# A change to a kernel

A Trainium2 kernel in Tile. Each change is traced through the code before it is run; then its result is given, and at the end why.

## The inputs

From the reference program:

~~~python
D_MODEL = 2048
BATCH = 1
SEQ = 256
DEPTH = 2
N_MEM = 256
GRID_W = 64
HEAD_DIM = 128
MIX_WIDTH = D_MODEL
MEM_HEADS = 4
MEM_WIDTH = MEM_HEADS * HEAD_DIM
TOK_WIDTH = MIX_WIDTH - MEM_WIDTH
CHUNK = 128
A_GROUPS = TOK_WIDTH // HEAD_DIM
A_GROUP_DIM = HEAD_DIM
Q_HEADS = TOK_WIDTH // HEAD_DIM
KV_HEADS = 4
Q_PER_KV = Q_HEADS // KV_HEADS
KV_WIDTH = KV_HEADS * HEAD_DIM
Q_BLOCK = 128
ROPE_THETA = 10000.0
ROPE_PAIRS = HEAD_DIM // 4
D_FF = ((8 * D_MODEL // 3 + 255) // 256) * 256
N_MIXERS = 2
N_A = (DEPTH + 1) // 2
N_B = DEPTH // 2
EPS = 1e-6
kernel_name = "hybrid_gmlp_axial_gqa_memory_encoder"
_drawn_inputs = setup_inputs
def setup_inputs(seed: int = 0) -> dict:
    key = jax.random.key(seed)
    ks = jax.random.split(key, 20)
    f32 = jnp.float32
    def nrm(k, shape, fan_in):
        return jax.random.normal(k, shape, f32) * (fan_in ** -0.5)
    def gain(k, shape):
        return 1.0 + 0.02 * jax.random.normal(k, shape, f32)
    return {
        "x": jax.random.normal(ks[0], (BATCH, SEQ, D_MODEL), f32),
        "mem": jax.random.normal(ks[1], (BATCH, N_MEM, D_MODEL), f32),
        "g_mix": gain(ks[2], (DEPTH, D_MODEL)),
        "g_ffn": gain(ks[3], (DEPTH, D_MODEL)),
        "w_in_a": nrm(ks[4], (N_A, D_MODEL, 2 * TOK_WIDTH + MEM_WIDTH), D_MODEL),
        "g_v_a": gain(ks[5], (N_A, TOK_WIDTH)),
        "w_spatial": nrm(ks[6], (N_A, A_GROUPS, CHUNK, CHUNK), CHUNK),
        "b_spatial": 0.02 * jax.random.normal(ks[7], (N_A, A_GROUPS, CHUNK), f32),
        "w_in_b": nrm(ks[8], (N_B, D_MODEL, TOK_WIDTH + 2 * KV_WIDTH + MEM_WIDTH), D_MODEL),
        "g_q_b": gain(ks[9], (N_B, HEAD_DIM)),
        "g_k_b": gain(ks[10], (N_B, HEAD_DIM)),
        "g_mem": gain(ks[11], (DEPTH, D_MODEL)),
        "w_mem_kv": nrm(ks[12], (DEPTH, D_MODEL, 2 * MEM_WIDTH), D_MODEL),
        "g_mq": gain(ks[13], (DEPTH, HEAD_DIM)),
        "g_mk": gain(ks[14], (DEPTH, HEAD_DIM)),
        "w_out": nrm(ks[15], (DEPTH, MIX_WIDTH, D_MODEL), MIX_WIDTH),
        "w_gate_up": nrm(ks[16], (DEPTH, D_MODEL, 2 * D_FF), D_MODEL),
        "w_down": nrm(ks[17], (DEPTH, D_FF, D_MODEL), D_FF),
    }
def setup_inputs(seed=0):
    import zlib
    import numpy as np
    out = dict(_drawn_inputs(seed))
    spreads = {}
    factors = {'g_mix': 3.162,
     'g_ffn': 3.025,
     'g_v_a': 4.681,
     'b_spatial': 4.845,
     'g_q_b': 8.0,
     'g_k_b': 8.0,
     'g_mem': 8.0,
     'g_mq': 8.0,
     'g_mk': 8.0}
    for name, (base, spread) in spreads.items():
        noise = np.random.default_rng([zlib.crc32(name.encode()), seed]).standard_normal(out[name].shape)
        drawn = base * np.exp(spread * noise) if base else spread * noise
        out[name] = __import__('jax').numpy.asarray(drawn.astype(out[name].dtype))
    for name, factor in factors.items():
        out[name] = (out[name] * factor).astype(out[name].dtype)
    return out
~~~

## The kernel

This version passes the check below.

~~~python
from contextlib import ExitStack
import numpy as np
import concourse.bass as bass
import concourse.tile as tile
from concourse import mybir
from concourse.masks import make_identity
from concourse._compat import with_exitstack
F32 = mybir.dt.float32
F32R = mybir.dt.float32r
U16 = mybir.dt.uint16
AF = mybir.ActivationFunctionType
ALU = mybir.AluOpType
AX = mybir.AxisListType
P = 128
D = 2048
S = 256
DEPTH = 2
HD = 128
TOK = 1536
MEMW = 512
DFF = 5632
GRID_W = 64
ROPE_THETA = 10000.0
EPS = 1e-6
NB = 512
NT = S // P
KD = D // P
KC2 = 2
KC4 = 4
MIX_TILES = 36
FFN_TILES = 26
W_TILES = 3
RAW_TILES = 4
KC3 = 3
COLUMNS = ("mix", "ffn", "mem")
class Parts:
    def __init__(self):
        self.ap, self.whole = {}, {}
    def put(self, kc, t, hi, lo):
        self.ap[kc, t] = (hi, lo)
    def get(self, kc, t):
        return self.ap[kc, t]
@with_exitstack
def encoder(ctx: ExitStack, tc: tile.TileContext, x, x_t, mem, mem_t, columns, w_in_a, g_v_a, spatial_t, w_in_b,
            g_q_b, g_k_b, w_mem_kv, g_mq, g_mk, w_out, w_gate_up, w_down, rope_c, rope_s, out):
    nc = tc.nc
    PS = bass.MemoryType.PSUM
    const = ctx.enter_context(tc.tile_pool(name="const", bufs=1))
    xp = ctx.enter_context(tc.tile_pool(name="xp", bufs=1))
    hp = ctx.enter_context(tc.tile_pool(name="hp", bufs=16))
    wp = ctx.enter_context(tc.tile_pool(name="wp", bufs=W_TILES))
    kp = ctx.enter_context(tc.tile_pool(name="kp", bufs=2))
    sp = ctx.enter_context(tc.tile_pool(name="sp", bufs=4))
    psa = ctx.enter_context(tc.tile_pool(name="psa", bufs=4, space=PS))
    room = {}
    uid = [0]
    def nm(s):
        uid[0] += 1
        return f"{s}_{uid[0]}"
    def big(dt=F32, shape=None):
        return room["p"].tile(shape or [P, NB], dt, tag="a", name=nm("a"))
    def small(n, long=False):
        return sp.tile([P, n], F32, tag=f"{'r' if long else 's'}{n}", name=nm(f"s{n}"), bufs=8 if long else 6)
    def open_rooms(scope, name, tiles, banks):
        room["p"] = scope.enter_context(tc.tile_pool(name=name, bufs=tiles, reuse_waits="tile"))
        room["m"] = scope.enter_context(tc.tile_pool(name=f"ps_{name}", bufs=4 // banks, space=PS))
        room["banks"] = banks
    def banks2():
        return room["m"].tile([P, 2, NB], F32, tag="m", name=nm("m"))
    def misc():
        if room["banks"] == 2:
            return banks2()[:, 0]
        return room["m"].tile([P, NB], F32, tag="m", name=nm("m"))
    def v4(a):
        return a.rearrange("p (c n) -> p c n", n=P)
    def bcast4(col):
        return col.unsqueeze(2).to_broadcast([P, 4, P])
    junk = kp.tile([P, 2 * P], F32, name="junk", bufs=1)
    clock = [0]
    queue = []
    def later(delay, fn):
        queue.append((clock[0] + delay, len(queue), fn))
    def tick():
        clock[0] += 1
        run_due(clock[0])
    def run_due(until):
        while True:
            due = sorted(q for q in queue if q is not None and q[0] <= until)
            if not due:
                return
            queue[due[0][1]] = None
            due[0][2]()
    def flush():
        run_due(1 << 30)
    ident = const.tile([P, P], F32, name="ident")
    make_identity(nc, ident)
    mhalf = const.tile([P, 8], F32, name="mhalf")
    nc.gpsimd.memset(mhalf, -0.5)
    X2 = [[xp.tile([P, 2, NB], F32, name=f"x_{t}_{i}") for i in range(2)] for t in range(NT)]
    X = [[X2[t][j // 2][:, j % 2] for j in range(4)] for t in range(NT)]
    def load_x(t, j):
        nc.sync.dma_start(X[t][j], x[0, t * P:(t + 1) * P, j * NB:(j + 1) * NB])
    cols = const.tile([P, len(COLUMNS) * 32 + 12], F32, name="cols")
    bcol = cols[:, len(COLUMNS) * 32:]
    def gslice(kind, l):
        at = 32 * COLUMNS.index(kind) + 16 * l
        return cols[:, at:at + 16]
    ghead, rope_t = {}, {}
    def held(tile, behind):
        nc.gpsimd.tensor_scalar(tile, behind, 1.0, 0.0, ALU.mult, ALU.add)
    def load_tables(l, behind=None):
        names = [(f"mq{l}", g_mq[l], True), (f"mk{l}", g_mk[l], False)]
        if l:
            names += [("q", g_q_b[0], True), ("k", g_k_b[0], False)]
            r = big()
            for i, (key, src) in enumerate((("c", rope_c), ("s", rope_s))):
                rope_t[key] = v4(r)[:, NT * i:NT * i + NT]
                nc.gpsimd.dma_start(rope_t[key], src.rearrange("(t p) d -> p t d", p=P))
        t = big()
        for i, (key, src, query) in enumerate(names):
            ghead[key] = t[:, i * P:(i + 1) * P]
            if behind is not None:
                held(ghead[key][:, :1], behind)
            nc.gpsimd.dma_start(ghead[key], src.partition_broadcast(P))
            if query:
                nc.gpsimd.tensor_scalar(ghead[key], ghead[key], HD ** -0.5, 0.0, ALU.mult, ALU.add)
    def rsqrt_mean(ss, n, width, r=None):
        m = small(n)
        nc.gpsimd.tensor_scalar(m, ss, 1.0 / width, EPS, ALU.mult, ALU.add)
        if r is None:
            r = small(n, long=True)
        nc.gpsimd.tensor_tensor(r, m, mhalf[:, :n], ALU.pow)
        return r
    def split(src, shape):
        hi = big(F32R, shape)
        lo = big(F32R, shape)
        nc.scalar.copy(hi, src)
        nc.vector.tensor_tensor(lo, src, hi.bitcast(F32), ALU.subtract)
        return hi, lo
    def matmul3(out, a, b, start, stop):
        nc.tensor.matmul(out, lhsT=a[0], rhs=b[0], start=start, stop=False)
        nc.tensor.matmul(out, lhsT=a[1], rhs=b[0], start=False, stop=False)
        nc.tensor.matmul(out, lhsT=a[0], rhs=b[1], start=False, stop=stop)
    def transpose4(src, dst):
        for c in range(4):
            nc.tensor.transpose(dst[:, c * P:(c + 1) * P], src[:, c * P:(c + 1) * P], ident)
    def turned(src, ticks, then, over=False):
        a, b = big(F32, [P, 4, P]), big(F32, [P, 4, P])
        planes, back = [i.bitcast(U16).rearrange("p c n -> p (c n)") for i in (a, b)]
        nc.scalar.copy(planes.rearrange("p (h n) -> p h n", h=2), src.bitcast(U16).rearrange("p (n h) -> p h n", h=2))
        nc.scalar.dma_start_transpose(back.rearrange("p (c n) -> p c n", n=P), planes)
        def finish():
            words = src.rearrange("p (c n) -> p c n", c=4) if over else a
            halves = (src.bitcast(U16) if over else planes).rearrange("p (n h) -> p n h", h=2)
            nc.scalar.copy(halves, back.rearrange("p (h n) -> p n h", h=2))
            then(words)
        later(ticks, finish)
    def square_sum(src, out):
        for i in range(2):
            nc.scalar.activation(junk, src[:, 2 * P * i:2 * P * (i + 1)], AF.Square, accum_out=out[:, i:i + 1])
    def norm_piece(src, t, j, g, parts, keep):
        tp = misc()
        transpose4(src, tp)
        gained(tp, t, j, g, parts, keep)
        return tp
    def kept(dt, shape):
        return hp.tile(shape, dt, tag="h", name=nm("h"))
    def gained(tp, t, j, g, parts, keep):
        hi = keep(F32R, [P, 4, P])
        lo = keep(F32R, [P, 4, P])
        for c in range(4):
            gc = g[:, 4 * j + c:4 * j + c + 1]
            nc.scalar.activation(hi[:, c, :], v4(tp)[:, c, :], AF.Copy, scale=gc)
            nc.vector.scalar_tensor_tensor(lo[:, c, :], v4(tp)[:, c, :], gc, hi[:, c, :].bitcast(F32), ALU.mult,
                                           ALU.subtract)
            parts.put(4 * j + c, t, hi[:, c, :], lo[:, c, :])
        parts.whole[j, t] = hi, lo
    def gained_pair(src, i, g, parts, keep):
        hi = keep(F32R, [P, 2, S])
        lo = keep(F32R, [P, 2, S])
        for c in range(2):
            gc = g[:, 2 * i + c:2 * i + c + 1]
            nc.scalar.activation(hi[:, c], src[:, c], AF.Copy, scale=gc)
            nc.vector.scalar_tensor_tensor(lo[:, c], src[:, c], gc, hi[:, c].bitcast(F32), ALU.mult, ALU.subtract)
            for t in range(NT):
                ts = slice(t * P, (t + 1) * P)
                parts.put(2 * i + c, t, hi[:, c, ts], lo[:, c, ts])
    class Norm:
        def __init__(self):
            self.ss = [small(8, long=True) for _ in range(NT)]
        def add(self, src, t, j):
            square_sum(src, self.ss[t][:, 2 * j:2 * j + 2])
        def finish(self, out=(None, None)):
            self.r = []
            for t in range(NT):
                tot = small(1)
                nc.vector.tensor_reduce(tot, self.ss[t], AX.X, ALU.add)
                self.r.append(rsqrt_mean(tot, 1, D, out[t]))
    def halves(raw, n, step=KC4):
        hi = wp.tile([P, KC4, NB], F32R, tag="whi", name=nm("whi"))[:, :n]
        lo = wp.tile([P, KC4, NB], F32R, tag="wlo", name=nm("wlo"))[:, :n]
        for c in range(0, n, step):
            cut = slice(c, min(c + step, n))
            nc.scalar.copy(hi[:, cut], raw[:, cut])
            nc.vector.tensor_tensor(lo[:, cut], raw[:, cut], hi[:, cut].bitcast(F32), ALU.subtract)
        return [(hi[:, c, :], lo[:, c, :]) for c in range(n)]
    class Linear:
        def __init__(self, parts, w, n0, nk=KD):
            self.parts, self.w, self.n0, self.left, self.first, self.raw = parts, w, n0, nk, True, {}
            self.acc = [psa.tile([P, NB], F32, tag="acc", name=nm("acc")) for _ in range(NT)]
        def fetch(self, k0, n, cuts=None, engine=nc.sync):
            if k0 not in self.raw:
                self.raw[k0] = wp.tile([P, KC4, NB], F32, tag="raw", name=nm("raw"), bufs=RAW_TILES)
            for c, m in cuts or [(0, n)]:
                src = self.w[(k0 + c) * P:(k0 + c + m) * P, self.n0:self.n0 + NB]
                engine.dma_start(self.raw[k0][:, c:c + m], src.rearrange("(c p) n -> p c n", p=P))
        def run(self, units, step=KC2):
            for k0, n in units:
                if k0 not in self.raw:
                    self.fetch(k0, n)
                raw = self.raw.pop(k0)
                parts = halves(raw[:, :n], n, step)
                for s in range(0, n, KC2):
                    m = min(KC2, n - s)
                    self.left -= m
                    for t in range(NT):
                        for c in range(m):
                            matmul3(self.acc[t], self.parts.get(k0 + s + c, t), parts[s + c],
                                    self.first and c == 0, self.left == 0 and c == m - 1)
                    self.first = False
                    tick()
            return self.acc
    kd = [(k, KC4) for k in range(0, KD, KC4)]
    def linear(parts, w, n0, units=kd, nk=KD):
        return Linear(parts, w, n0, nk).run(units)
    def activation_sums(a0, a1, apart=False):
        if apart:
            q = room["p"].tile([P, KC3, NB], F32, tag="T", name=nm("T"), bufs=2)[:, 0].rearrange("p (c n) -> p c n", n=P)
        else:
            q = big(F32, [P, 4, P])
        nc.vector.tensor_tensor(q[:, 0], a1[:, 0], a1[:, 1], ALU.subtract)
        nc.vector.tensor_tensor(q[:, 2], a1[:, 0], a0[:, 0], ALU.subtract)
        nc.vector.tensor_tensor(q[:, 1], a0[:, 0], q[:, 0], ALU.subtract)
        nc.vector.tensor_tensor(q[:, 3], a0[:, 1], q[:, 1], ALU.subtract)
        if apart:
            hi, lo = [kp.tile([P, 4, P], F32R, tag="sg", name=nm("sg"), bufs=2) for _ in range(2)]
            nc.scalar.copy(hi, q)
            nc.vector.tensor_tensor(lo, q, hi.bitcast(F32), ALU.subtract)
        else:
            hi, lo = split(q, [P, 4, P])
        return [(hi[:, i, :], lo[:, i, :]) for i in range(4)]
    class Columns(list):
        def __init__(self, whole):
            self.whole = whole
            super().__init__(whole[:, n] for n in range(2))
    class Pair:
        def __init__(self, parts, sums, w, na, nb, order, fast, into=None, onto=None):
            self.parts, self.sums, self.w, self.na, self.nb = parts, sums, w, na, nb
            self.into, self.onto = into, onto
            self.bank, self.two, self.part, self.ready = {}, {}, {}, {}
            self.order, self.fast = order, fast
            some = [i for i in order if i in fast]
            many = len(order) - len(some)
            self.of = {1: len(some), 5: len(some), 6: len(some), 7: len(some), 8: 2 * many}
            self.most = len(some) + 2 * many
            self.inmost = some[-1] if some else None
            self.out = into
        def run(self, follow=None):
            for n, i in enumerate(self.order):
                self.prepare(i)
                if n + 1 < len(self.order):
                    self.prepare(self.order[n + 1])
                elif follow:
                    follow.prepare(follow.order[0])
                (self.seven if i in self.fast else self.eight)(i, *self.ready.pop(i))
                if i == self.inmost:
                    self.inner()
        def prepare(self, i):
            if i in self.ready:
                return
            raw = self.fetch(i)
            self.ready[i] = (raw,)
            if i in self.fast:
                T = room["p"].tile([P, KC3, NB], F32, tag="T", name=nm("T"), bufs=2)
                w01 = raw[:, 0].unsqueeze(1).to_broadcast([P, 2, NB])
                nc.vector.tensor_tensor(T[:, :2], raw[:, 1:4:2], w01, ALU.add)
                nc.vector.tensor_tensor(raw[:, 0], T[:, 0], raw[:, 3], ALU.add)
                nc.vector.tensor_tensor(T[:, 2], raw[:, 0], raw[:, 2], ALU.add)
                self.ready[i] = raw, T
        def fetch(self, i):
            raw = wp.tile([P, KC4, NB], F32, tag="raw", name=nm("raw"), bufs=RAW_TILES)
            rows = slice(2 * i * P, (2 * i + 2) * P)
            for cut, n0 in ((slice(1, 3), self.na), (slice(0, 4, 3), self.nb)):
                nc.sync.dma_start(raw[:, cut], self.w[rows, n0:n0 + NB].rearrange("(c p) n -> p c n", p=P))
            return raw
        def add(self, name, a, b):
            if name not in self.bank:
                if name in (1, 5, 6, 7):
                    both = (1, 6) if name in (1, 6) else (5, 7)
                    self.two[both] = banks2()
                    self.bank.update({one: self.two[both][:, i] for i, one in enumerate(both)})
                else:
                    self.bank[name] = psa.tile([P, NB], F32, tag="acc", name=nm("acc"))
            self.part.setdefault(name, 0)
            self.part[name] += 1
            matmul3(self.bank[name], a, b, self.part[name] == 1, self.part[name] == self.of.get(name, self.most))
        def seven(self, i, raw, T):
            t2, w00, w10, w11 = halves(raw, KC4)
            t1, t3, t4 = halves(T, KC3)
            get, (q5, s2, q7, q3) = self.parts.get, self.sums[i]
            k0, k1 = 2 * i, 2 * i + 1
            inner = [(1, get(k0, 0), w00), (6, s2, t2), (5, q5, t1), (7, q7, t3)]
            outer = [(2, get(k1, 0), w10), (3, q3, w11), (4, get(k1, 1), t4)]
            if self.bank:
                inner, outer = inner[:2] + outer[:2], inner[2:] + outer[2:]
            for some in (inner, outer):
                for name, a, b in some:
                    self.add(name, a, b)
                tick()
        def eight(self, i, raw):
            done = i == self.order[-1]
            w01, w00, w10, w11 = halves(raw, 4)
            get, k0, k1 = self.parts.get, 2 * i, 2 * i + 1
            for t, names in ((0, (2, 3)), (1, (4, 8))):
                for name, pair in zip(names, ((w00, w10), (w01, w11))):
                    self.add(name, get(k0, t), pair[0])
                    self.add(name, get(k1, t), pair[1])
                if done:
                    self.outer(t)
                tick()
        def inner(self):
            b = self.bank
            E = room["p"].tile([P, 4, NB], F32, tag="e", name=nm("e"), bufs=1)
            nc.scalar.copy(E[:, 0], b[1])
            nc.vector.tensor_tensor(E[:, 3], b[6], E[:, 0], ALU.subtract)
            nc.vector.tensor_tensor(E[:, 1:3], self.two[5, 7], E[:, 3:].to_broadcast([P, 2, NB]), ALU.add)
            nc.vector.tensor_tensor(E[:, 3], b[5], E[:, 2], ALU.add)
            if self.into:
                for t in range(NT):
                    later(1 + t, lambda t=t: self.add_inner(E, t))
            self.whole = E
            self.out = self.into or [[E[:, 2 * t + n] for n in range(2)] for t in range(NT)]
        def add_inner(self, E, t):
            o = self.into[t]
            if t:
                nc.vector.tensor_tensor(o[0], o[0], E[:, 2], ALU.subtract)
                nc.vector.tensor_tensor(o[1], o[1], E[:, 3], ALU.add)
            else:
                nc.vector.tensor_tensor(o.whole, o.whole, E[:, :2], ALU.add)
        def outer(self, t):
            o = self.out
            for n, name in enumerate(((2, 3), (4, 8))[t]):
                op = ALU.subtract if name == 4 and not self.into else ALU.add
                nc.vector.tensor_tensor(o[t][n], self.bank[name], o[t][n], op)
            if self.onto:
                nc.gpsimd.dma_start(self.onto[t], self.whole[:, 2 * t:2 * t + 2], accum_op=ALU.add)
    def head_norm(acc, r, gain, rope=False):
        ss = small(8)
        for t in range(NT):
            for h in range(4):
                hs = slice(h * P, (h + 1) * P)
                nc.scalar.activation(junk[:, :P], acc[t][:, hs], AF.Square, scale=r[t],
                                     accum_out=ss[:, 4 * t + h:4 * t + h + 1])
        rh = rsqrt_mean(ss, 8, HD)
        res = []
        for t in range(NT):
            rr = small(4)
            nc.vector.tensor_scalar(rr, rh[:, 4 * t:4 * t + 4], r[t], None, ALU.mult)
            qn = big()
            for h in range(4):
                hs = slice(h * P, (h + 1) * P)
                nc.vector.scalar_tensor_tensor(qn[:, hs], acc[t][:, hs], rr[:, h:h + 1], gain, ALU.mult, ALU.mult)
            if rope:
                q5 = qn.rearrange("p (n a h e) -> p n a h e", a=2, h=2, e=32)
                t1 = big()
                nc.vector.tensor_tensor(v4(t1), v4(qn), rope_t["c"][:, t, :].unsqueeze(1).to_broadcast([P, 4, P]), ALU.mult)
                t2 = big()
                t25 = t2.rearrange("p (n a h e) -> p n a h e", a=2, h=2, e=32)
                rs4 = rope_t["s"][:, t, :].rearrange("p (a h e) -> p a h e", h=2, e=32)
                for h in range(2):
                    nc.vector.tensor_tensor(t25[:, :, :, h, :], q5[:, :, :, 1 - h, :],
                                            rs4[:, :, h, :].unsqueeze(1).to_broadcast([P, 4, 2, 32]), ALU.mult)
                nc.vector.tensor_tensor(t1, t1, t2, ALU.add)
                qn = t1
            res.append(qn)
        return res
    def heads_T(qn):
        hi = [big(F32R, [P, 2, S]) for _ in range(2)]
        lo = [big(F32R, [P, 2, S]) for _ in range(2)]
        for t in range(NT):
            ts = slice(t * P, (t + 1) * P)
            tp = misc()
            transpose4(qn[t], tp)
            for pr in range(2):
                src = v4(tp)[:, 2 * pr:2 * pr + 2, :]
                nc.scalar.copy(hi[pr][:, :, ts], src)
                nc.vector.tensor_tensor(lo[pr][:, :, ts], src, hi[pr][:, :, ts].bitcast(F32), ALU.subtract)
        return hi, lo
    def attend(qn, waits, keys, values, kv_of, kc0, parts, dma=False):
        st = {}
        def head(p, h):
            return p[0][h // 2][:, h % 2, :], p[1][h // 2][:, h % 2, :]
        def queries():
            st["qT"] = heads_T(qn)
        def scores(pr):
            for h in (2 * pr, 2 * pr + 1):
                kp_ = head(keys(), kv_of(h))
                qp_ = head(st["qT"], h)
                sc = misc()
                for t in range(NT):
                    ts = slice(t * P, (t + 1) * P)
                    matmul3(sc[:, t * S:(t + 1) * S], (qp_[0][:, ts], qp_[1][:, ts]), kp_, True, True)
                nmx = small(2)
                nc.vector.tensor_reduce(nmx, sc.rearrange("p (t k) -> p t k", t=NT), AX.X, ALU.max, negate=True)
                pe = big()
                sm = small(2)
                for t in range(NT):
                    nc.scalar.activation(pe[:, t * S:(t + 1) * S], sc[:, t * S:(t + 1) * S], AF.Exp,
                                         bias=nmx[:, t:t + 1], accum_out=sm[:, t:t + 1])
                rcp = small(2)
                nc.vector.reciprocal(rcp, sm)
                for t in range(NT):
                    nc.vector.tensor_scalar(pe[:, t * S:(t + 1) * S], pe[:, t * S:(t + 1) * S], rcp[:, t:t + 1], None,
                                            ALU.mult)
                st["p", h] = pe
        def turn(pr):
            for h in (2 * pr, 2 * pr + 1):
                pn = st["p", h]
                if dma:
                    def halves_of(whole, h=h):
                        hi, lo = split(whole.rearrange("p (t k) n -> p k t n", t=NT), [P, 2, NT, P])
                        st["t", h] = [a.rearrange("p k t n -> p (k t n)") for a in (hi, lo)]
                    turned(pn, 3, halves_of, True)
                    continue
                pt = misc()
                for t in range(NT):
                    for kc in range(2):
                        nc.tensor.transpose(pt[:, kc * S + t * P:kc * S + (t + 1) * P],
                                            pn[:, t * S + kc * P:t * S + (kc + 1) * P], ident)
                st["t", h] = split(pt, [P, NB])
        def weigh(pr):
            V = values()
            po = misc()
            for hh in range(2):
                h = 2 * pr + hh
                kv = kv_of(h)
                phi, plo = st["t", h]
                for kc in range(2):
                    vhi, vlo = V[kc]
                    vs, ks = slice(kv * P, (kv + 1) * P), slice(kc * S, (kc + 1) * S)
                    matmul3(po[:, hh * S:(hh + 1) * S], (vhi[:, vs], vlo[:, vs]), (phi[:, ks], plo[:, ks]),
                            kc == 0, kc == 1)
            hi, lo = split(po.rearrange("p (h s) -> p h s", h=2), [P, 2, S])
            for hh in range(2):
                for t in range(NT):
                    ts = slice(t * P, (t + 1) * P)
                    parts.put(kc0 + 2 * pr + hh, t, hi[:, hh, ts], lo[:, hh, ts])
        later(waits[0], queries)
        for wait, f in zip(waits[1:], (scores, turn, weigh)):
            for pr in range(2):
                later(wait + pr, lambda f=f, pr=pr: f(pr))
    def scaled(acc, r):
        res = []
        for t in range(NT):
            hi = big(F32R)
            lo = big(F32R)
            nc.scalar.activation(hi, acc[t], AF.Copy, scale=r[t])
            nc.vector.scalar_tensor_tensor(lo, acc[t], r[t], hi.bitcast(F32), ALU.mult, ALU.subtract)
            res.append((hi, lo))
        return res
    mem_r = [const.tile([P, 1], F32, name=f"mem_r{t}") for t in range(NT)]
    class Memory:
        def __init__(self, l):
            self.l, self.parts, self.r = l, Parts(), mem_r
            if l == 0:
                self.norm = Norm()
        def prep(self, delay, apart, behind=None):
            def load(i):
                m = big(shape=[P, 2, S])
                if behind:
                    held(m[:, 0, :1], behind.r[0])
                nc.gpsimd.dma_start(m, mem_t[:, 2 * i:2 * i + 2])
                later(3, lambda: gained_pair(m, i, gslice("mem", self.l), self.parts, big))
                if self.l == 0:
                    j, t = i // 2, i % 2
                    rows = big()
                    held(rows[:, :1], behind.r[0])
                    nc.gpsimd.dma_start(rows, mem[0, t * P:(t + 1) * P, j * NB:(j + 1) * NB])
                    later(3, lambda: squares(rows, j, t))
            def squares(rows, j, t):
                self.norm.add(rows, t, j)
                if (j, t) == (3, NT - 1):
                    self.norm.finish(self.r)
            for i in range(8):
                later(delay + apart * i, lambda i=i: load(i))
        def keys(self):
            acc = linear(self.parts, w_mem_kv[self.l], 0)
            kn = head_norm(acc, self.r, ghead[f"mk{self.l}"])
            def turn():
                self.kT = heads_T(kn)
            later(4, turn)
        def values(self):
            self.V = scaled(linear(self.parts, w_mem_kv[self.l], NB), self.r)
        def attend(self, acc, r, parts, waits, dma):
            attend(head_norm(acc, r, ghead[f"mq{self.l}"]), waits, lambda: self.kT, lambda: self.V, lambda h: h, TOK // P,
                   parts, dma)
    def add_residual(acc, j, norm, g, parts, dma):
        def turn(t):
            if dma:
                turned(X[t][j], 2, lambda a: gained(a.rearrange("p c n -> p (c n)"), t, j, g, parts, kept))
            else:
                norm_piece(X[t][j], t, j, g, parts, kept)
            norm.add(X[t][j], t, j)
            if j == 3 and t == NT - 1:
                norm.finish()
        for t in range(NT):
            if acc:
                nc.vector.tensor_tensor(X[t][j], acc[t], X[t][j], ALU.add)
            later(1 + t, lambda t=t: turn(t))
    def residual_turns(j, norm, g, parts):
        add_residual(None, j, norm, g, parts, j < 2)
    hT = Parts()
    norm = Norm()
    for l in range(DEPTH):
        scope = ExitStack()
        open_rooms(scope, f"mix{l}", MIX_TILES, 1)
        cat = Parts()
        m = Memory(l)
        if l == 0:
            w = w_in_a[0]
            v = [[None] * 3 for _ in range(NT)]
            sb = [[None] * 3 for _ in range(NT)]
            ssv = [small(6, long=True) for _ in range(NT)]
            rv = [None] * NT
            wsT = [None] * 3
            gv = [None] * 3
            def load_spatial(i):
                wsT[i] = big()
                nc.gpsimd.dma_start(v4(wsT[i]), spatial_t[i])
                gv[i] = big()
                nc.gpsimd.dma_start(gv[i], g_v_a[0, i * NB:(i + 1) * NB].partition_broadcast(P))
            def gate_rms(t):
                tot = small(1)
                nc.vector.tensor_reduce(tot, ssv[t], AX.X, ALU.add)
                rv[t] = rsqrt_mean(tot, 1, TOK)
                for c in range(3):
                    nc.vector.scalar_tensor_tensor(v[t][c], v[t][c], rv[t], gv[c], ALU.mult, ALU.mult)
            def gate(t, c):
                sps = misc()
                for g in range(4):
                    gs = slice(g * P, (g + 1) * P)
                    nc.tensor.matmul(sps[:, gs], lhsT=wsT[c][:, gs], rhs=v[t][c][:, gs], start=True, stop=True)
                sb[t][c] = v[t][c]
                nc.vector.tensor_tensor(v4(sb[t][c]), v4(sps), bcast4(bcol[:, 4 * c:4 * c + 4]), ALU.add)
            def turn_u(us, t, c):
                def parts(whole):
                    hi, lo = split(whole, [P, 4, P])
                    for i in range(4):
                        cat.put(4 * c + i, t, hi[:, i, :], lo[:, i, :])
                turned(us, 3, parts, True)
            def load_turned(i):
                turned_x[i] = big(shape=[P, 2, S])
                nc.sync.dma_start(turned_x[i], x_t[:, 2 * i:2 * i + 2])
            def first_piece(i):
                gained_pair(turned_x.pop(i), i, gslice("mix", 0), hT, kept)
            def first_squares(j):
                for t in range(NT):
                    norm.add(X[t][j], t, j)
            def warm_up(n):
                bank = misc()
                for _ in range(n):
                    nc.tensor.matmul(bank[:, :P], lhsT=ident, rhs=ident, start=True, stop=True)
            turned_x = {}
            lin = Linear(hT, w, TOK)
            nc.scalar.dma_start(cols, columns)
            load_turned(0)
            lin.fetch(0, KC4, [(0, 1)], nc.scalar)
            nc.scalar.activation(junk[:, :8], mhalf, AF.Square)
            warm_up(12)
            lin.fetch(0, KC4, [(1, 1)])
            load_turned(1)
            lin.fetch(0, KC4, [(2, 2)])
            for i in (2, 3):
                load_turned(i)
            lin.fetch(4, KC4, [(0, 2), (2, 2)])
            for i in (4, 5):
                load_turned(i)
            first_piece(0)
            first_piece(1)
            lin.run([(0, KC4)], 1)
            lin.fetch(8, KC4, [(0, 2), (2, 2)])
            for i in (6, 7):
                load_turned(i)
            for i in (2, 3):
                first_piece(i)
            lin.run([(4, KC4)])
            lin.fetch(12, KC4, [(0, 2), (2, 2)])
            for i in (4, 5):
                first_piece(i)
            lin.run([(8, KC4)])
            for i in (6, 7):
                first_piece(i)
            lin.run([(12, KC4)])
            acc = lin.acc
            for j in range(4):
                later(j, lambda j=j: [load_x(t, j) for t in range(NT)])
                later(2 + j, lambda j=j: first_squares(j))
            later(6, norm.finish)
            later(7, lambda: load_tables(0, norm.r[0]))
            m.prep(7, 2, norm)
            for i in range(3):
                later(10 + i, lambda i=i: load_spatial(i))
            def gated(c, acc):
                for t in range(NT):
                    v[t][c] = big()
                    nc.scalar.activation(v[t][c], acc[t], AF.Gelu, scale=norm.r[t])
                    square_sum(v[t][c], ssv[t][:, 2 * c:2 * c + 2])
            later(7, lambda: gated(0, acc))
            for c in (1, 2):
                gated(c, linear(hT, w, TOK + c * NB))
            for t in range(NT):
                gate_rms(t)
                for c in range(3):
                    later(3 + 3 * t + c, lambda t=t, c=c: gate(t, c))
            m.attend(linear(hT, w, 2 * TOK), norm.r, cat, (4, 13, 17, 26), True)
            m.keys()
            m.values()
            for c in range(3):
                acc = linear(hT, w, c * NB)
                for t in range(NT):
                    u = big()
                    nc.scalar.activation(u, acc[t], AF.Gelu, scale=norm.r[t])
                    nc.vector.tensor_tensor(u, u, sb[t][c], ALU.mult)
                    later(1 + t, lambda u=u, t=t, c=c: turn_u(u, t, c))
        else:
            w = w_in_b[0]
            own = {}
            load_tables(1)
            m.prep(20, 2)
            acc = linear(hT, w, TOK)
            kn = head_norm(acc, norm.r, ghead["k"], True)
            def turn_k(kn=kn):
                own["k"] = heads_T(kn)
            later(7, turn_k)
            own["v"] = scaled(linear(hT, w, TOK + MEMW), norm.r)
            for c in range(3):
                acc = linear(hT, w, c * NB)
                attend(head_norm(acc, norm.r, ghead["q"], True), (5, 6, 11, 14), lambda: own["k"], lambda: own["v"],
                       lambda h, c=c: (4 * c + h) // 3, 4 * c, cat)
            m.attend(linear(hT, w, TOK + 2 * MEMW), norm.r, cat, (4, 13, 18, 20), False)
            m.keys()
            m.values()
        hF = Parts()
        norm = Norm()
        units = kd if l else [(12, KC4), (0, KC4), (4, KC4), (8, KC4)]
        for j in range(4):
            acc = linear(cat, w_out[l], j * NB, units)
            add_residual(acc, j, norm, gslice("ffn", l), hF, j < 3)
        room.clear()
        scope.close()
        scope = ExitStack()
        open_rooms(scope, f"ffn{l}", FFN_TILES, 2)
        sums = {}
        fast = (0, 1, 2)
        def feature_sums(i):
            j, c = i // 2, 2 * (i % 2)
            whole = []
            for t in range(NT):
                hi, lo = hF.whole[j, t]
                a = big(F32, [P, 2, P])
                nc.vector.tensor_tensor(a, hi[:, c:c + 2].bitcast(F32), lo[:, c:c + 2].bitcast(F32), ALU.add)
                whole.append(a)
            sums[i] = activation_sums(*whole)
        for i in fast:
            later(2 + 2 * i, lambda i=i: feature_sums(i))
        hT = Parts()
        next_norm = Norm()
        for chunk in (range(0, 4), range(4, 8), range(8, 11)):
            aT, aS, half = Parts(), {}, {}
            last = chunk[-1] == 10
            quick = [2 * f + 1 for f in (chunk[:1 + l] if last else (*chunk[:2], chunk[-1]))]
            def turn_a(a, t, f, ticks, aT=aT, aS=aS, half=half, quick=quick, ends=chunk[-1]):
                turned(a, ticks, lambda whole: split_a(whole, t, f, aT, aS, half, quick, ends), True)
            def split_a(whole, t, f, aT, aS, half, quick, ends):
                i = 2 * f + 1
                if i in quick and f < ends:
                    half[i, t] = big(F32, [P, 2, P])
                    nc.scalar.copy(half[i, t], whole[:, 2:4])
                    if t == NT - 1:
                        aS[i] = activation_sums(half[i, 0], half[i, 1])
                hi, lo = split(whole, [P, 4, P])
                if i in quick and f == ends:
                    half[i, t] = whole[:, 2:4]
                    if t == NT - 1:
                        aS[i] = activation_sums(half[i, 0], half[i, 1], True)
                for i in range(4):
                    aT.put(4 * f + i, t, hi[:, i, :], lo[:, i, :])
            pairs = {}
            for f in chunk:
                order, some = ((3, 4, 5, 0, 6, 1, 7, 2), 2) if f == 0 else ((0, 3, 1, 4, 2, 5, 6, 7), 3)
                pairs[f] = Pair(hF, sums, w_gate_up[l], f * NB, DFF + f * NB, order, fast[:some])
            for f, g in pairs.items():
                g.run(pairs.get(f + 1))
                for t in range(NT):
                    a = kp.tile([P, NB], F32, tag="sg", name=nm("sg"), bufs=2)
                    nc.scalar.activation(a, g.out[t][0], AF.Silu, scale=norm.r[t])
                    nc.vector.scalar_tensor_tensor(a, g.out[t][1], norm.r[t], a, ALU.mult, ALU.mult)
                    wait, ticks = (3, 2) if f == chunk[-1] else (11, 3)
                    later(wait + t, lambda a=a, t=t, f=f, ticks=ticks: turn_a(a, t, f, ticks))
            every = [2 * f + c for f in chunk for c in range(2)]
            pairs = []
            for jj in range(2):
                some = quick if l or not last or not jj else []
                order = [i for i in every if i not in some]
                for n, i in enumerate(some):
                    order.insert(1 + n + jj if last else (0, 2, 4 + (not jj))[n], i)
                into = [Columns(X2[t][jj]) for t in range(NT)] if last else None
                onto = None if last else [X2[t][jj] for t in range(NT)]
                pairs.append(Pair(aT, aS, w_down[l], 2 * jj * NB, (2 * jj + 1) * NB, order, some, into, onto))
            for jj, g in enumerate(pairs):
                g.run(None if jj else pairs[1])
                for j in (2 * jj, 2 * jj + 1):
                    if last and l < DEPTH - 1:
                        residual_turns(j, next_norm, gslice("mix", l + 1), hT)
                    elif last:
                        for t in range(NT):
                            parts = 2 if j == 3 and t == NT - 1 else 1
                            for i in range(parts):
                                cs = slice(i * NB // parts, (i + 1) * NB // parts)
                                eng = nc.scalar if i else nc.sync
                                eng.dma_start(out[0, t * P:(t + 1) * P, j * NB + cs.start:j * NB + cs.stop],
                                              X[t][j][:, cs])
        norm = next_norm
        room.clear()
        scope.close()
    flush()
def rope_tables():
    n = HD // 4
    rows, cols = np.divmod(np.arange(S), GRID_W)
    freqs = np.float32(ROPE_THETA) ** (-np.arange(n, dtype=np.float32) / np.float32(n))
    ar = rows.astype(np.float32)[:, None] * freqs
    ac = cols.astype(np.float32)[:, None] * freqs
    c = np.concatenate([np.cos(ar), np.cos(ar), np.cos(ac), np.cos(ac)], axis=-1)
    s = np.concatenate([-np.sin(ar), np.sin(ar), -np.sin(ac), np.sin(ac)], axis=-1)
    return c.astype(np.float32), s.astype(np.float32)
_INS = ["x", "x_t", "mem", "mem_t", "columns", "w_in_a", "g_v_a", "spatial_t", "w_in_b", "g_q_b", "g_k_b", "w_mem_kv",
        "g_mq", "g_mk", "w_out", "w_gate_up", "w_down"]
def laid_out(inputs):
    given = {name: np.asarray(a) for name, a in inputs.items()}
    def turned(a):
        return a[0].T.reshape(KD, P, S).transpose(1, 0, 2)
    given["x_t"], given["mem_t"] = turned(given["x"]), turned(given["mem"])
    vectors = [given[f"g_{kind}"].reshape(2 * KD, P).T for kind in COLUMNS]
    given["columns"] = np.concatenate(vectors + [given["b_spatial"][0].T], axis=1)
    given["spatial_t"] = given["w_spatial"][0].reshape(3, 4, P, P).transpose(0, 3, 1, 2)
    return {name: np.ascontiguousarray(given[name]) for name in _INS}
def kernel(**inputs):
    import concourse.bacc as bacc
    from concourse.bass_utils import run_bass_kernel_spmd
    nc = bacc.Bacc("TRN2", target_bir_lowering=False, num_devices=1)
    given = laid_out(inputs)
    given["rope_c"], given["rope_s"] = rope_tables()
    arrays, args = {}, []
    for name, a in given.items():
        arrays[f"in_{name}"] = a
        args.append(nc.dram_tensor(f"in_{name}", a.shape, mybir.dt.from_np(a.dtype), kind="ExternalInput").ap())
    args.append(nc.dram_tensor("out_0", (1, S, D), F32, kind="ExternalOutput").ap())
    with tile.TileContext(nc, schedule_with_timeline_sim=True) as tc:
        encoder(tc, *args)
    res = run_bass_kernel_spmd(nc, [arrays], core_ids=[0])
    return res.results[0]["out_0"]
~~~

## The check

Each version is built for the chip and then run in the instruction-level simulator with its race detector on. The run must end, and the outputs must be finite and agree with the reference within bounds. A version can fail by a data race, a semaphore race, a deadlock, NaN or inf, wrong values, a read of memory that it has not written, or a refusal by the build. The simulator fills memory that was never written with NaN and refuses most reads of bytes that still belong to an earlier tile. Tile gives a tile its slot at its first write; tiles of one tag take their slots in the order in which the code first writes them, while other ready work may be reordered; a deadlock over slots is found when the kernel is built.

## Change 1, to the kernel above

~~~diff
--- before.py
+++ after.py
@@ -144,15 +144,15 @@
     def transpose4(src, dst):
         for c in range(4):
             nc.tensor.transpose(dst[:, c * P:(c + 1) * P], src[:, c * P:(c + 1) * P], ident)
-    def turned(src, ticks, then, over=False):
+    def turned(src, ticks, then, over=False, copy=nc.scalar.copy):
         a, b = big(F32, [P, 4, P]), big(F32, [P, 4, P])
         planes, back = [i.bitcast(U16).rearrange("p c n -> p (c n)") for i in (a, b)]
-        nc.scalar.copy(planes.rearrange("p (h n) -> p h n", h=2), src.bitcast(U16).rearrange("p (n h) -> p h n", h=2))
+        copy(planes.rearrange("p (h n) -> p h n", h=2), src.bitcast(U16).rearrange("p (n h) -> p h n", h=2))
         nc.scalar.dma_start_transpose(back.rearrange("p (c n) -> p c n", n=P), planes)
         def finish():
             words = src.rearrange("p (c n) -> p c n", c=4) if over else a
             halves = (src.bitcast(U16) if over else planes).rearrange("p (n h) -> p n h", h=2)
-            nc.scalar.copy(halves, back.rearrange("p (h n) -> p n h", h=2))
+            copy(halves, back.rearrange("p (h n) -> p n h", h=2))
             then(words)
         later(ticks, finish)
     def square_sum(src, out):
@@ -384,24 +384,29 @@
                 qn = t1
             res.append(qn)
         return res
-    def heads_T(qn):
+    def heads_T(qn, dma=False):
         hi = [big(F32R, [P, 2, S]) for _ in range(2)]
         lo = [big(F32R, [P, 2, S]) for _ in range(2)]
-        for t in range(NT):
+        def halves_of(t, whole):
             ts = slice(t * P, (t + 1) * P)
-            tp = misc()
-            transpose4(qn[t], tp)
             for pr in range(2):
-                src = v4(tp)[:, 2 * pr:2 * pr + 2, :]
+                src = whole[:, 2 * pr:2 * pr + 2, :]
                 nc.scalar.copy(hi[pr][:, :, ts], src)
                 nc.vector.tensor_tensor(lo[pr][:, :, ts], src, hi[pr][:, :, ts].bitcast(F32), ALU.subtract)
+        for t in range(NT):
+            if dma:
+                turned(qn[t], 3, lambda whole, t=t: halves_of(t, whole), True, nc.vector.tensor_copy)
+            else:
+                tp = misc()
+                transpose4(qn[t], tp)
+                halves_of(t, v4(tp))
         return hi, lo
-    def attend(qn, waits, keys, values, kv_of, kc0, parts, dma=False):
+    def attend(qn, waits, keys, values, kv_of, kc0, parts, dma=None, dma_heads=False):
         st = {}
         def head(p, h):
             return p[0][h // 2][:, h % 2, :], p[1][h // 2][:, h % 2, :]
         def queries():
-            st["qT"] = heads_T(qn)
+            st["qT"] = heads_T(qn, dma_heads)
         def scores(pr):
             for h in (2 * pr, 2 * pr + 1):
                 kp_ = head(keys(), kv_of(h))
@@ -430,7 +435,7 @@
                     def halves_of(whole, h=h):
                         hi, lo = split(whole.rearrange("p (t k) n -> p k t n", t=NT), [P, 2, NT, P])
                         st["t", h] = [a.rearrange("p k t n -> p (k t n)") for a in (hi, lo)]
-                    turned(pn, 3, halves_of, True)
+                    turned(pn, 3, halves_of, True, dma)
                     continue
                 pt = misc()
                 for t in range(NT):
@@ -622,7 +627,7 @@
                 gate_rms(t)
                 for c in range(3):
                     later(3 + 3 * t + c, lambda t=t, c=c: gate(t, c))
-            m.attend(linear(hT, w, 2 * TOK), norm.r, cat, (4, 13, 17, 26), True)
+            m.attend(linear(hT, w, 2 * TOK), norm.r, cat, (4, 13, 17, 26), nc.scalar.copy)
             m.keys()
             m.values()
             for c in range(3):
@@ -636,18 +641,19 @@
             w = w_in_b[0]
             own = {}
             load_tables(1)
-            m.prep(20, 2)
+            m.prep(28, 2)
             acc = linear(hT, w, TOK)
             kn = head_norm(acc, norm.r, ghead["k"], True)
             def turn_k(kn=kn):
-                own["k"] = heads_T(kn)
+                own["k"] = heads_T(kn, True)
             later(7, turn_k)
             own["v"] = scaled(linear(hT, w, TOK + MEMW), norm.r)
             for c in range(3):
                 acc = linear(hT, w, c * NB)
-                attend(head_norm(acc, norm.r, ghead["q"], True), (5, 6, 11, 14), lambda: own["k"], lambda: own["v"],
-                       lambda h, c=c: (4 * c + h) // 3, 4 * c, cat)
-            m.attend(linear(hT, w, TOK + 2 * MEMW), norm.r, cat, (4, 13, 18, 20), False)
+                attend(head_norm(acc, norm.r, ghead["q"], True), ((4, 8, 13, 16), (4, 8, 13, 16), (5, 6, 11, 14))[c],
+                       lambda: own["k"], lambda: own["v"], lambda h, c=c: (4 * c + h) // 3, 4 * c, cat,
+                       None, c < 2)
+            m.attend(linear(hT, w, TOK + 2 * MEMW), norm.r, cat, (4, 13, 18, 20), None)
             m.keys()
             m.values()
         hF = Parts()
~~~

### Trace

1. The diff, hunk by hunk.
   - `turned` takes `copy`, which does both plane copies. It touches the `a` and `b` tiles of tag "a" and `src`, which with `over` it also writes.
   - `heads_T` gains `dma`. With it there is no `misc()` bank; two "a" tiles per t come in, and hi/lo are written three ticks later.
   - `attend` has `dma=None`, now a copy function, and `dma_heads`.
   - `turned(pn, 3, halves_of, True, dma)` passes that function on. The layer 0 call passes `nc.scalar.copy`; the layer 1 memory call passes `None`.
   - `m.prep(20, 2)` becomes `m.prep(28, 2)`.
   - `turn_k` turns by DMA. The q blocks c=0,1 turn by DMA with waits (4, 8, 13, 16); c=2 keeps (5, 6, 11, 14).

2. Is `nc.vector.tensor_copy` legal and exact on U16? Source and destination are SBUF. The Trainium skill's VectorE page says fp32 arithmetic is exact for integers below 2^24, so 65535 survives. `whole[:, 2 * pr:2 * pr + 2, :]` is [P,2,128], as `v4(tp)` gave. The old reads of PSUM become reads of SBUF. Nothing fails here.

3. Are the delayed hi/lo written before being read? Each `linear` has 4 units of 2 ticks, so 8 ticks. From the start of layer 1, K ends at 8, V at 16, q0 at 24, q1 at 32, q2 at 40, memory queries at 48.
   - `turn_k` runs at 15 and its finish at 18; the first `scores` is at 32.
   - q0: queries 28, finish 31, scores 32 and 33, turn 37 and 38, weigh 40 and 41.
   - q1: queries 36, finish 39, scores 40 and 41, turn 45 and 46, weigh 48 and 49.
   - q2: queries 45, scores 46 and 47, turn 51 and 52, weigh 54 and 55.
   
   Every write precedes its read in code. `halves_of` binds `t=t`.

4. Does the later `prep` reach `m.keys`? Loads fall at 28, 30, ... 42 and `gained_pair` at 31, ... 45; `m.keys` starts after 48. The parts exist by then.

5. Do two transposing streams arise? All of them go through `nc.scalar.dma_start_transpose`, one issuing engine, so the two-stream corruption in the Trainium skill's DMA page does not arise.

6. Slots of tag "a": `MIX_TILES = 36`, each tile 2 KiB. Live tiles early on: 2 tables, 4 of V, 4 of kT, making 10 at tick 18. At 28 to 31 q0 adds two `b` and then four hi/lo, reaching at most 21. No shortage.

7. Tick 39, the tightest point of the DMA head turn. Live after `gained_pair` 4: tables 2, V 4, kT 4, q0's turned probabilities 8, qn 2, b 2, memory pairs 10, m5 1, total 33. The first `finish` ends b0 (32), then four hi/lo are written while qn0 is still read: 36. It just fits.

8. Tick 40. `weigh` of q0 pr0 frees 4 and writes 2. q1's `scores(0)` reads kv 1 and 1, which end the two kT tiles of index 0; c=2 has kv 2,3,3,3, all in index 1. This lowers the count by two from there: 30 before q2's `head_norm`, whose rope peak is 34. It fits.

9. Ticks 41 to 43: q0's second `weigh`, q1's second `scores`, pairs 5 and 6, load 7. Live: gain table 1, V 4, kT 2, cat of q0 4, q1's pe 4, qn of q2 2, pairs 0 to 6 14, m7 1. Total 32.

10. Tick 45, in queue order: q1 `turn(0)`, q2 `queries`, `gained_pair` 7. The turn replaces 2 pe by 4 tiles: 34. The queries write 4 hi/lo and end 2 qn: 36. Pair 7 needs two more before m7 ends. Can a later instruction free slots? Yes: the transposes of q1 `turn(1)` only write PSUM banks, so they can run ahead and end pe of heads 2 and 3. After pair 7 the count is 35.

11. Tick 46: q1 `turn(1)`, queued at 32, precedes q2 `scores(0)`, queued at 40. Its two `split` calls write hi2, lo2, hi3, lo3 before any pe of q2. The matmuls for q2 heads 0 and 1 can run ahead into two "m" banks, ending qT index 0 (2 tiles). That gives 33, then hi2, lo2, hi3 fill 36. lo3 has no slot.

12. Which of the 36 can end without a first write that comes after lo3? They are: gain table 1, V 4, kT 2, cat 4, q1 probabilities 7, qT of q2 index 1 2, memory pairs 16.
    - kT and qT need the matmul of q2 head 3. There are `4 // banks` = 4 banks: pt of head 3 is held until lo3, sc of heads 0 and 1 are held until their pe (written after lo3), and sc of head 2 takes the bank that pt of head 2 left. Head 3 gets none.
    - q1's probabilities and V need `po` of `weigh`, at 48, after sc of head 3 in tag "m". Blocked.
    - Memory pairs need both `m.keys` and `m.values`. `psa` has 4 "acc" banks: the memory query linear holds 2 until `head_norm` writes qn (tag "a", after lo3), and keys hold 2. Values cannot start.
    - The gain table is read at 48 and 56, after blocked writes. cat waits for `w_out`.
    
    Nothing frees a slot.

13. Does the same count condemn the passing code? There q1 turns at 43 and 44 and weighs at 46 and 47. At its lo3 the set is 1 + 4 + 2 + 4 + 8 + 16 = 35 plus 2 qn, and those qn end through q2's transposes into two free banks. Then `weigh(0)` of q1 at 46 stands before q2's scores in tag "m", so 4 probabilities end and the four hi/lo fit. Later, around 52, the query accumulators are already released, so keys and values can run ahead and end the pairs. The model agrees with that version passing.

14. The remaining places: `m.attend(..., None)` takes the PE branch in `turn`, and layer 0's bound method is truthy, so its DMA branch is unchanged. `w_out` reads parts 12 to 15 at 70 and later, after `weigh` at 68 and 69.

15. Weighing: values, ordering and legality hold. The new waits put q1's weighing behind q2's scores while all 16 memory tiles are live, so 37 tiles are needed in 36 slots with no release reachable. The margin is a single tile, but it holds on every schedule with first writes in code order. The forecast is a slot deadlock found when the kernel is built.

Verdict before the run: it deadlocks (chance of passing: 14 in 100).

### Result

The version deadlocked.

~~~text
DeadlockException: Deadlock detected!
Tile m_1533_9124 (needed by I-9125, InstMatmult from kernel.py::141) is waiting for a slot of tag 'm' of pool 'ps_mix1' (bufs=4); all of that tag's slots are held by m_1512_9044, m_1515_9053, m_1520_9070, m_1528_9107.
Tile a_1514_9050 (needed by I-9052, InstTensorTensor from kernel.py::138) is waiting for a slot of tag 'a' of pool 'mix1' (bufs=36); all of that tag's slots are held by a_1243_7660, a_1302_8035, a_1304_8037, a_1309_8058, a_1310_8059, a_1311_8062, a_1312_8063, a_1362_8379, a_1363_8380, a_1401_8538, a_1402_8539, a_1407_8578, a_1408_8579, a_1427_8648, a_1428_8649, a_1439_8706, a_1440_8707, a_1443_8749, a_1444_8750, a_1472_8861, a_1473_8862, a_1484_8899, a_1485_8900, a_1490_8939, a_1491_8940, a_1496_8982, a_1497_8983, a_1499_8991, a_1500_8992, a_1502_8996, a_1504_8998, a_1507_9017, a_1508_9018, a_ [cut]
Tile acc_1596_9463 (needed by I-9473, InstMatmult from kernel.py::141) is waiting for a slot of tag 'acc' of pool 'psa' (bufs=4); all of that tag's slots are held by acc_1466_8826, acc_1467_8827, acc_1548_9197, acc_1549_9198.
Tile whi_1634_9653 (needed by I-9655, InstTensorCopy from kernel.py::204) is waiting for a slot of tag 'whi' of pool 'wp' (bufs=3); all of that tag's slots are held by whi_1599_9467, whi_1602_9499, whi_1611_9553.
Tile raw_1671_9861 (needed by I-9862, InstDMACopy from kernel.py::216) is waiting for a slot of tag 'raw' of pool 'wp' (bufs=4); all of that tag's slots are held by raw_1633_9651, raw_1644_9695, raw_1653_9745, raw_1665_9812.
If the tiles on a line above must be live at the same time, raise bufs= for their tag or give some of them another tag.
  line 774, in kernel: with tile.TileContext(nc, schedule_with_timeline_sim=True) as tc:
~~~

## Trying a fix

Steps 11 and 12 found it: a_1514 is lo3 of q1, the four held m banks are pt of head 3 (m_1512) and three scores of q2, and m_1533 is the fourth. A repair must put q1's weighing before q2's scores; its own waits do that.

~~~diff
--- before.py
+++ after.py
@@ -651,5 +651,5 @@
             for c in range(3):
                 acc = linear(hT, w, c * NB)
-                attend(head_norm(acc, norm.r, ghead["q"], True), ((4, 8, 13, 16), (4, 8, 13, 16), (5, 6, 11, 14))[c],
+                attend(head_norm(acc, norm.r, ghead["q"], True), ((4, 8, 13, 16), (4, 8, 11, 14), (5, 6, 11, 14))[c],
                        lambda: own["k"], lambda: own["v"], lambda h, c=c: (4 * c + h) // 3, 4 * c, cat,
                        None, c < 2)
~~~

q1 scores at 40 and 41, turns at 43 and 44, weighs at 46 and 47. After lo3 exactly 36 tiles are live. q2's transposes end two and q1's first weighing, ahead of q2's scores in tag "m", ends four: 30. Four hi/lo and pair 7 reach 36, then m7 ends. From there the order is the passing version's. The risk is this zero margin, or a fault in the DMA turns that the deadlock hid; both look small. Chance of passing: 84 in 100.

The patched version passed the check.

The run confirms that q1's waits `(4, 8, 11, 14)` let the build finish and the values agree; the patched version was not run on a chip. It does not test the forecast's counts of 30 and 36 one by one. The patch cures the fault by order alone. That order is one repair and not, as the try's "must" has it, the only one: the message itself offers a higher `bufs` or another tag, and neither was run. It gives up two ticks between q1's scores and its turning; the DMA head turns and `m.prep(28, 2)` stay. No other place needs mending.

## Why change 1 failed

The deciding rule is in the description of the check: a tile takes its slot at its first write, and within a tag first writes keep code order. A stage that would end tiles is therefore no help while it queues, in another tag that has no slot left for it, behind a stage that waits for those tiles' slots. Before the change the common waits `(5, 6, 11, 14)` put q1's first `weigh` ahead of q2's `scores` in tag "m".

On a chip. The build stops while the instructions are being ordered, so no program exists and nothing reaches a chip.

The trace in hindsight. The forecast was right. Steps 11 and 12 decided it, and the message agrees: 33 "a" holders are printed whole before the cut, and "acc" is held by two pairs while `acc_1596_9463` waits, likely memory queries, keys and values. The recount gives 33 then 36 in step 7, 32 in step 9, 36 then 35 in step 10, and 1 + 4 + 2 + 4 + 7 + 2 + 16 = 36 in step 12. The message shows the tag full when lo3 asks; that one more tile would have been enough is the trace's count, since no run with 37 slots is shown. The patched version passed, so the check found no second fault behind this one. Step 13's account of the earlier passing order is not shown in that detail by any run.

To carry over. When delays of queued stages change in a kernel with shared slot tags, list the first writes of each tag in the new order and check, where both tags can be full, that the stage which frees tiles does not queue in the one tag behind a stage that needs, in the other, a slot those tiles hold.
